# A change to a kernel

A Trainium2 kernel in Tile for eight cores. Each change is traced through the code before it is run; then its result is given, and at the end why.

## The inputs

From the reference program:

~~~python
D_MODEL = 1024
BATCH = 1
SEQ = 1024
DEPTH = 1
CTX_LEN = 256
GRID_W = 64
MIX_WIDTH = D_MODEL
POOL_WIDTH = MIX_WIDTH // 2
POOL_GROUPS = 4
POOL_GROUP_W = POOL_WIDTH // POOL_GROUPS
POOL_WINDOWS = (2, 4, 8, 16)
GLA_WIDTH = MIX_WIDTH - POOL_WIDTH
GLA_HEADS = 4
GLA_DV = GLA_WIDTH // GLA_HEADS
GLA_DK = GLA_DV // 2
GLA_QK = GLA_HEADS * GLA_DK
GATE_RANK = 16
GATE_NORM = 16.0
CHUNK = 32
N_EXPERTS = 16
N_GROUPS = 4
EXPERTS_PER_GROUP = N_EXPERTS // N_GROUPS
TOP_K = 2
D_EXPERT = D_MODEL // 2
MOE_BLOCK = 128
N_MOD = 6
EPS = 1e-6
IN_SPLITS = (POOL_WIDTH, POOL_WIDTH + GLA_QK, POOL_WIDTH + 2 * GLA_QK,
             POOL_WIDTH + 2 * GLA_QK + GLA_WIDTH, POOL_WIDTH + 2 * GLA_QK + 2 * GLA_WIDTH)
IN_WIDTH = IN_SPLITS[-1] + 2 * GATE_RANK
kernel_name = "hybrid_pool_gla_moe_prefix_dit"
_drawn_inputs = setup_float32
def setup_float32(seed: int = 0) -> dict:
    key = jax.random.key(0)
    ks = jax.random.split(key, 22)
    nrm = lambda kk, shape, scale: scale * jax.random.normal(kk, shape, jnp.float32)
    return {
        "x": nrm(ks[0], (BATCH, SEQ, D_MODEL), 1.0),
        "c": nrm(ks[1], (BATCH, D_MODEL), 1.0),
        "ctx": nrm(ks[2], (BATCH, CTX_LEN, D_MODEL), 1.0),
        "c_ctx": nrm(ks[3], (D_MODEL,), 1.0),
        "w_mod": nrm(ks[4], (DEPTH, D_MODEL, N_MOD * D_MODEL), 0.5 * D_MODEL ** -0.5),
        "b_mod": nrm(ks[5], (DEPTH, N_MOD * D_MODEL), 0.02),
        "norm1": 1.0 + nrm(ks[6], (DEPTH, D_MODEL), 0.05),
        "norm2": 1.0 + nrm(ks[7], (DEPTH, D_MODEL), 0.05),
        "w_in": nrm(ks[8], (DEPTH, D_MODEL, IN_WIDTH), D_MODEL ** -0.5),
        "w_gk2": nrm(ks[9], (DEPTH, 2, GATE_RANK, GLA_QK), GATE_RANK ** -0.5),
        "b_gk": nrm(ks[10], (DEPTH, 2, GLA_QK), 0.5),
        "w_pool": nrm(ks[11], (DEPTH, POOL_GROUPS, POOL_GROUP_W, POOL_GROUP_W), POOL_GROUP_W ** -0.5),
        "pool_scale": 1.0 + nrm(ks[12], (DEPTH, POOL_WIDTH), 0.1),
        "gla_gain": 1.0 + nrm(ks[13], (DEPTH, GLA_DV), 0.05),
        "w_out": nrm(ks[14], (DEPTH, MIX_WIDTH, D_MODEL), MIX_WIDTH ** -0.5),
        "w_router": nrm(ks[15], (D_MODEL, N_EXPERTS), D_MODEL ** -0.5),
        "router_bias": nrm(ks[16], (N_EXPERTS,), 0.01),
        "w1": nrm(ks[17], (DEPTH, N_EXPERTS, D_MODEL, D_EXPERT), D_MODEL ** -0.5),
        "w3": nrm(ks[18], (DEPTH, N_EXPERTS, D_MODEL, D_EXPERT), D_MODEL ** -0.5),
        "w2": nrm(ks[19], (DEPTH, N_EXPERTS, D_EXPERT, D_MODEL), D_EXPERT ** -0.5),
        "norm_f": 1.0 + nrm(ks[20], (D_MODEL,), 0.05),
    }
def setup_float32(seed=0):
    import zlib
    import numpy as np
    out = dict(_drawn_inputs(seed))
    spreads = {}
    factors = {'ctx': 4.025, 'c_ctx': 4.714, 'gla_gain': 3.256}
    for name, (base, spread) in spreads.items():
        noise = np.random.default_rng([zlib.crc32(name.encode()), seed]).standard_normal(out[name].shape)
        drawn = base * np.exp(spread * noise) if base else spread * noise
        out[name] = __import__('jax').numpy.asarray(drawn.astype(out[name].dtype))
    for name, factor in factors.items():
        out[name] = (out[name] * factor).astype(out[name].dtype)
    return out
def setup_inputs():
    return {k: jnp.asarray(v).astype(jnp.bfloat16) for k, v in setup_float32(0).items()}
~~~

## The kernel

This version passes the check below. Parts that the changes do not touch are left out, as marked.

~~~python
import numpy as np
import ml_dtypes
from concourse import mybir, bass
from concourse.libnrt import PhysicalAddress, get_dma_mask_from_physical, logical_to_physical_core_id
ALL = ("core_a", "core_b", "hbm")
GRP = [list(range(8))]
BF = mybir.dt.bfloat16
F32 = mybir.dt.float32
OP = mybir.AluOpType
AF = mybir.ActivationFunctionType
AX = mybir.AxisListType
CAP = 40
GROUPS = ((0, 16), (16, 16), (32, 8))
# ... lines 14 to 33 left out
def _tables():
# ... lines 35 to 37 left out
    ident = np.eye(128)
# ... lines 39 to 52 left out
    early = np.concatenate([ident, np.ones((128, 128))], 1)
# ... lines 54 to 68 left out
def kernel(tc, ins, outs):
    nc = tc.nc
    V, A, T, G, S = nc.vector, nc.scalar, nc.tensor, nc.gpsimd, nc.sync
    out = outs[0]
    early_np, late_np, rows_np, cols_np = _tables()
    early_d = nc.inline_tensor(early_np, name="early_tab")
    late_d = nc.inline_tensor(late_np, name="late_tab")
    rows_d = nc.inline_tensor(rows_np, name="rows_tab")
    cols_d = nc.inline_tensor(cols_np, name="cols_tab")
    def bc(ap, shape):
        return ap.to_broadcast(shape)
    def after(load, inst):
        tc.add_manual_dep(load.ins, inst.ins.name,
                          mybir.DependencyInfo(mybir.DependencyClass.Sync, mybir.DependencyReason.DATA),
                          reason="load issue order")
    NS = 2 * CAP
    with tc.sbuf_pool(name="rx", bufs=1) as rx, tc.sbuf_pool(name="sb", bufs=1) as sb, \
            tc.sbuf_pool(name="wk", bufs=1) as wk, tc.psum_pool(name="ps", bufs=8) as ps, tc.manual_schedule():
        def bank(shape, dt=F32, name="bank"):
            return ps.tile(shape, dt, tag="b", name=name)
        def warmup(n):
            w = bank([128, 256], name="wb")
            for _ in range(n):
                T.matmul(w[:], ident, early[:], start=True, stop=True)
        def sload(dst, src, eng=None):
            return (eng or S).dma_start(out=dst, in_=src)
        m1g = rx.tile([128, 8, 32], F32, name="m1g")
        m2g = rx.tile([128, 8, 32], F32, name="m2g")
        kvr = rx.tile([128, 8, 2, 2, 33], BF, name="kvr")
        snr = rx.tile([128, 8, 2, 32], BF, name="snr")
        ug = rx.tile([128, 8, 512], BF, name="ug")
# ... lines 100 to 103 left out
        def preload(func, src=None):
            A.activation(warm[:, 1:2], warm[:, 0:1] if src is None else src, func)
        preload(AF.Tanh)
        cp = sb.tile([2, 128], BF, name="cp")
        sload(cp[0:1, :], ins["c"][:, :])
        sload(cp[1:2, :], ins["c_ctx"][:].rearrange("(o p) -> o p", o=1), A)
        xt = sb.tile([128, 1024], BF, name="xt")
# ... lines 111 to 120 stand in the diff
        sload(vp[0:48, :], ins["b_mod"][0, :].rearrange("(a p) -> a p", p=128), G)
        sload(vp[48:56, :], ins["norm1"][0, :].rearrange("(a p) -> a p", p=128), G)
        sload(vp[56:64, :], ins["norm2"][0, :].rearrange("(a p) -> a p", p=128), G)
        sload(vp[64:68, :], ins["pool_scale"][0, :].rearrange("(a p) -> a p", p=128), G)
        winQK = sb.tile([128, 8, 512], BF, tag="W0", name="winQK")
        def load_win(lo, hi, tag, nm):
            t = winQK[:, :, lo - 512:hi - 512] if tag == "W0" else sb.tile([128, 8, hi - lo], BF, tag=tag, name="win" + nm)
            return t, sload(t[:], ins["w_in"][0, :, lo:hi].rearrange("(k p) f -> p k f", p=128))
        winR, _ = load_win(2048, 2080, "WR", "R")
# ... lines 130 to 134 left out
        winK, _ = load_win(768, 1024, "W0", "K")
        late = sb.tile([128, late_np.shape[1]], BF, name="late")
        KST = late[:, 0:256].rearrange("p (d f) -> p d f", d=2)
        KT = late[:, 256:1280].rearrange("p (d f) -> p d f", d=2)
        QT = late[:, 1280:1536].rearrange("p (d f) -> p d f", d=2)
        MASK = late[:, 1536:1792].rearrange("p (d f) -> p d f", d=2)
        TRI = KST[:, 1, :]
        IOTA = late[:, 1792:1792 + CAP]
        mhalf = sb.tile([128, 4], F32, name="mhalf")
# ... lines 144 to 149 stand in the diff
        for g in range(4):
            V.memset(w4[:, g:g + 1], 4.0 - g)
        gates = {}
        wm2 = sb.tile([128, 4096], BF, tag="wm2", name="wm2")
        rowt = sb.tile([128, 64], BF, name="rowt")
        colt = sb.tile([128, 5, 128], BF, name="colt")
        gainb = sb.tile([128, 128], BF, name="gainb")
        wpool = sb.tile([128, 4, 128], BF, name="wpool")
        wr = sb.tile([128, 8, 16], BF, name="wr")
# ... lines 159 to 182 stand in the diff
            free = list(cc.sems)
            def gather(dst, src_, pat, mode):
                r = free.pop(0)
                inc = cc.remote_dma_broadcast_einops(dst, src_, remote_sem=r, **{mode: pat})
                cc.wait_inc(r, inc, acquire=[dst])
            th0 = wk.tile([2, 128], F32, name="th0")
            A.activation(th0[:], cp[:], AF.Tanh, scale=0.5)
# ... lines 190 to 201 left out
            m1 = sb.tile([128, 32], F32, name="m1")
            m1i = V.tensor_copy(m1[:], pm1[:].rearrange("p a b -> p (a b)"))
            after(gates["m1"], m1i)
            gather(m1g[:], m1[:], "R p f -> S p R f", "repeat")
            def rstd_of(ss, n, width, nm):
                m = wk.tile([128, width], F32, name=nm + "_m")
                V.tensor_scalar(m[:], ss, 1.0 / n, 1e-6, OP.mult, OP.add)
                r = sb.tile([128, width], F32, name=nm)
# ... lines 210 to 217 stand in the diff
            rs1 = rstd_of(ss[:], 1024.0, 2, "rs1")
            xn = sb.tile([128, 1024], BF, tag="xn", name="xn")
            V.tensor_scalar(xn[:], xt[:], rs1[:, 0:1], None, OP.mult)
# ... lines 221 to 231 stand in the diff
            V.tensor_copy(vT[:], pv[:])
            bm, n1T, n2T, psT = vT[:, 0:48], vT[:, 48:56], vT[:, 56:64], vT[:, 64:68]
            pxr = bank([128, 8, 128], BF)
            for k in range(8):
                T.transpose(pxr[:, k, :], xt[:, k * 128:(k + 1) * 128], ident)
            warmup(16)
            m1r = wk.tile([128, 16, 2], F32, name="m1r")
            V.tensor_reduce(m1r[:].rearrange("p a b -> p (a b)"), m1g[:].rearrange("p r f -> p f r"), AX.X, OP.add)
            mA = sb.tile([128, 8, 2], F32, name="mA")
            mB = sb.tile([128, 8, 2], F32, name="mB")
            b1 = bc(bm[:, 0:16].rearrange("p (a o) -> p a o", o=1), [128, 16, 2])
            n1p = wk.tile([128, 8, 2], F32, name="n1p")
            V.scalar_tensor_tensor(n1p[:], b1[:, 8:16, :], 1.0, bc(n1T.rearrange("p (a o) -> p a o", o=1), [128, 8, 2]), OP.add, OP.mult)
# ... lines 245 to 270 stand in the diff
            spc = sb.tile([32, 512], BF, name="spc")
            A.activation(spx[:], plx[:], AF.Softplus, scale=-1.0)
# ... lines 273 to 338 stand in the diff
            V.tensor_copy(kT[:], pqk[:, 2:4, :])
            negi = sb.tile([128, 128], BF, name="negi")
# ... lines 341 to 352 stand in the diff
                pb = bank([128, 256])
# ... lines 354 to 392 stand in the diff
                    pp = bank([128, 2, 128])
                    for pair in range(2):
                        c4 = d * 2 + pair
                        for c in range(4):
                            T.matmul(pp[:, pair, c * 32:c * 32 + 32], kts[c4][64 * par:64 * par + 64, c, :],
                                     qts[c4][64 * par:64 * par + 64, 0, c * 32:c * 32 + 32], start=True, stop=True)
# ... lines 399 to 429 stand in the diff
                    for d in range(2):
                        T.matmul(po[par][:, pair, :], qts[d * 2 + pair][64 * par:64 * par + 64, 1, :],
                                 snr[64 * par:64 * par + 64, pair * 4:pair * 4 + 4, d, :], start=False, stop=(d == 1), skip_group_check=True)
            sso = sb.tile([128, 4], F32, name="sso")
            for par in range(2):
                for pair in range(2):
                    jk = wk.tile([128, 128], BF, name="jk")
# ... lines 437 to 442 stand in the diff
                    h = 2 * pair + par
                    V.scalar_tensor_tensor(gl[:, h, :], po[par][:, pair, :], rso[:, h:h + 1], gate[:, h, :], OP.mult, OP.mult)
            mixP = sb.tile([128, 4, 128], BF, name="mixP")
            mixG = sb.tile([128, 4, 128], BF, name="mixG")
# ... lines 447 to 470 left out
            for e in range(2):
                for i, nm in enumerate(("w1", "w3")):
                    t = sb.tile([128, 8, 512], BF, tag=wtag[2 * e + i], name=f"{nm}s{e}")
                    ld = sload(t[:], ins[nm][0, e, :, :].rearrange("(k p) f -> p k f", p=128))
                    if e == 1:
                        gates.setdefault("x", ld)
                    w13s.append(t)
                t = sb.tile([128, 4, 1024], BF, tag=("wm2", "rowm")[e], name=f"w2s{e}")
# ... lines 479 to 505 stand in the diff
                for dch in range(8):
                    for c in range(4):
                        T.matmul(py[dch // 4][:, dch % 4, :], wouth[dch // 4][:, half * 4 + c, (dch % 4) * 128:(dch % 4 + 1) * 128], mx[:, c, :],
                                 start=(half == 0 and c == 0 and dch % 4 == 0), stop=(half == 1 and c == 3), skip_group_check=True)
            x2T = [wk.tile([128, 4, 128], F32, tag=("f2k", "f2k2")[i], name=f"x2T{i}") for i in range(2)]
            sq = [sb.tile([128, 4, 128], BF, tag="xn", name="sq0"), sb.tile([128, 4, 128], BF, tag="cn", name="sq1")]
            x2b = [sb.tile([128, 4, 128], BF, name=f"x2b{i}") for i in range(2)]
            for hf in range(2):
# ... lines 514 to 520 stand in the diff
                T.matmul(plg[:], x2T[k // 4][:, k % 4, :], wr2[:, k, :], start=(k == 0), stop=(k == 7))
            pss = bank([128, 1])
            for k in range(8):
                T.matmul(pss[:], sq[k // 4][:, k % 4, :], ones[:, 0:1], start=(k == 0), stop=(k == 7))
            rs2 = rstd_of(pss[:], 1024.0, 1, "rs2")
            x2n = [sb.tile([128, 512], BF, name=f"x2n{i}") for i in range(2)]
# ... lines 527 to 538 stand in the diff
            V.tensor_tensor(prs[:, :, 0:3], sbz[:, :, 0:3], sbz[:, :, 1:4], OP.add)
            V.tensor_tensor(prs[:, :, 3:5], sbz[:, :, 0:2], sbz[:, :, 2:4], OP.add)
            V.tensor_tensor(prs[:, :, 5:6], sbz[:, :, 0:1], sbz[:, :, 3:4], OP.add)
            gsc = wk.tile([128, 4], F32, name="gsc")
            V.tensor_reduce(gsc[:], prs[:], AX.X, OP.max)
            gmax = wk.tile([128, 1], F32, name="gmax")
# ... lines 545 to 554 left out
            V.tensor_tensor(v16[:], sbz[:], bc(gm[:], [128, 4, 4]), OP.add)
            m8 = wk.tile([128, 8], F32, name="m8")
            V.max(m8[:], v16[:].rearrange("p a b -> p (a b)"))
            V.tensor_copy(rp[:, 0:2], m8[:, 0:2])
            vr = wk.tile([128, 4, 4], F32, name="vr")
            V.match_replace(vr[:].rearrange("p a b -> p (a b)"), rp[:], v16[:].rearrange("p a b -> p (a b)"), BIG)
# ... lines 561 to 567 stand in the diff
            V.scalar_tensor_tensor(posm[:], ppos[:], 1.0, self_, OP.add, OP.mult)
            P = [sb.tile([128, 8, CAP], BF, tag=f"kt{b}", name=f"P{b}") for b in range(2)]
            for b in range(2):
                V.tensor_tensor(P[b][:], bc(IOTA.rearrange("p (o f) -> p o f", o=1), [128, 8, CAP]),
                                bc(posm[:, b * 8:b * 8 + 8].rearrange("p (e o) -> p e o", o=1), [128, 8, CAP]), OP.is_equal)
            warmup(8)
            xsend = [sb.tile([128, 8, 4 * NS], BF, tag=f"xs{i}", name=f"xsend{i}") for i in range(2)]
            for hf in range(2):
                for kk in range(4):
                    k = hf * 4 + kk
                    for b in range(2):
                        pd = bank([128, 4, NS])
                        T.matmul(pd[:].rearrange("p a b -> p (a b)"), x2n[hf][:, kk * 128:(kk + 1) * 128],
                                 P[b][:].rearrange("p e f -> p (e f)"), start=True, stop=True)
                        dst = xsend[hf][:, b * 4:b * 4 + 4, kk * NS:(kk + 1) * NS]
                        if b == 0:
                            V.tensor_scalar(dst, pd[:], A2[:, k:k + 1], sx2[:, k:k + 1], OP.mult, OP.add)
                        else:
                            xi = A.activation(dst, pd[:], AF.Identity, bias=sx2[:, k:k + 1], scale=A2[:, k:k + 1])
# ... lines 587 to 626 stand in the diff
                for hc in range(4):
                    p1 = bank([128, 8, CAP])
                    p3 = bank([128, 8, CAP])
                    for k in range(8):
                        T.matmul(p1[:], w13s[2 * e][:, k, hc * 128:(hc + 1) * 128], xe[k // 4][:, k % 4, e], start=(k == 0), stop=(k == 7))
                    for k in range(8):
                        T.matmul(p3[:], w13s[2 * e + 1][:, k, hc * 128:(hc + 1) * 128], xe[k // 4][:, k % 4, e], start=(k == 0), stop=(k == 7))
                    s1 = wk.tile([128, 8, CAP], BF, name=f"s1{hc % 2}")
# ... lines 635 to 640 stand in the diff
                        pyy = bank([8 * n, 512])
                        for hc in range(4):
                            T.matmul(pyy[:], hTt[j][:, hc].rearrange("p r a -> p (r a)"), w2s[e][:, hc, hf * 512:(hf + 1) * 512], start=(hc == 0), stop=(hc == 3))
                        V.tensor_tensor(ysend[:, hf * 512:(hf + 1) * 512], pyy[:], gx2b[0:8 * n, hf * 512:(hf + 1) * 512], OP.mult)
                    gather(yrt[e][j][:], ysend[:], "R (S a) f -> S (R a) f", "rearrange")
        with tc.collective(replica_groups=GRP, shared_outs=[og[0][:], og[1][:]], sems=2, stream="fin") as cc:
            p3s = [bank([128, 512], name="p3a"), bank([128, 512], name="p3b")]
            ssf = sb.tile([128, 2], F32, name="ssf")
            pn = [wk.tile([128, 512], F32, tag="f2k", name="pn0"), wk.tile([128, 512], F32, tag="f2k2", name="pn1")]
# ... lines 650 to 667 left out
            for arm in tc.SwitchCoreId([mybir.EngineType.Pool]):
# ... lines 669 to 673 left out
                if rank == 0:
                    cc.wait_entry_barrier(synchronizes=[])
                    n = sum(bin(get_dma_mask_from_physical(phys(q), me)).count("1") for q in range(1, 8))
                    for i in range(2):
                        cc.wait_inc(cc.sems[i], n, acquire=[og[i][:]], expected_ns=1500)
                else:
                    pa = PhysicalAddress.from_phys(phys(0), node_id=arm.node_id_4)
                    for i in range(2):
                        cc.remote_dma(og[i][:, rank, :], ot[i][:], remote_sem=cc.sems[i], pid=pa.pnc, routing_id=pa.rid,
# ... lines 683 to 688 left out
~~~

## The check

Each version is built for the chip and then run in the instruction-level simulator with its race detector on. The run must end, and the outputs must be finite and agree with the reference within bounds. A version can fail by a data race, a semaphore race, a deadlock, NaN or inf, wrong values, a read of memory that it has not written, or a refusal by the build. The simulator fills memory that was never written with NaN and refuses most reads of bytes that still belong to an earlier tile. Tile gives a tile its slot at its first write; tiles of one tag take their slots in the order in which the code first writes them, while other ready work may be reordered; a deadlock over slots is found when the kernel is built.

## Change 1, to the kernel above

~~~diff
--- before.py
+++ after.py
@@ -111,10 +111,10 @@
         sload(xt[:], ins["x"][0, :, :])
         wm1 = sb.tile([128, 2048], BF, tag="wm1", name="wm1")
         sload(wm1[:], ins["w_mod"][0, :, 0:2048])
+        early = sb.tile([128, 256], BF, name="early")
+        sload(early[:], early_d[:, :], A)
         ct = sb.tile([32, 1024], BF, name="ct")
         sload(ct[:], ins["ctx"][0, :, :], A)
-        early = sb.tile([128, 256], BF, name="early")
-        sload(early[:], early_d[:, :], A)
         ident = early[:, 0:128]
         ones = early[:, 128:256]
         vp = sb.tile([68, 128], BF, name="vp")
@@ -144,6 +144,10 @@
         V.memset(mhalf[:], -0.5)
         onesf = sb.tile([128, 128], F32, name="onesf")
         V.memset(onesf[:], 1.0)
+        ss = sb.tile([128, 2], F32, name="ss")
+        V.memset(ss[:], 1.0)
+        rT = sb.tile([33, 160], BF, name="rT")
+        V.memset(rT[32:33, :], 1.0)
         rp = sb.tile([128, 8], F32, name="rp")
         V.memset(rp[:], -BIG)
         w4 = sb.tile([128, 4], F32, name="w4")
@@ -159,24 +163,22 @@
         rbias = sb.tile([128, 16], BF, name="rbias")
         wouth = [sb.tile([128, 8, 512], BF, tag=f"og{i}", name=f"wout{i}") for i in range(2)]
         normfb = sb.tile([128, 1024], BF, name="normfb")
+        pid = S.partition_id()
+        gates["m1"] = sload(rowt[:], rows_d[bass.ds(pid, 1), :, :].rearrange("o p f -> (o p) f"))
+        sload(colt[:], cols_d[:, :].rearrange("p (g f) -> p g f", g=5))
         winV, ld = load_win(1024, 1536, "W1", "V")
-        gates["m1"] = ld
         sload(late[:, 0:256], late_d[:, 0:256])
-        pid = S.partition_id()
-        sload(rowt[:], rows_d[bass.ds(pid, 1), :, :].rearrange("o p f -> (o p) f"))
-        sload(colt[:], cols_d[:, :].rearrange("p (g f) -> p g f", g=5))
         winU, _ = load_win(0, 512, "W2", "U")
         winQ, _ = load_win(512, 768, "W0", "Q")
         sload(late[:, 256:], late_d[:, 256:])
         sload(gainb[:], ins["gla_gain"][0:1, :].to_broadcast([128, 128]))
         sload(rbias[:], ins["router_bias"][:].rearrange("(o e) -> o e", o=1).to_broadcast([128, 16]))
-        winG, gates["kv"] = load_win(1536, 2048, "W3", "G")
+        gates["kv"] = sload(wm2[:], ins["w_mod"][0, :, 2048:6144])
         sload(wpool[:], ins["w_pool"][0, :, :, :].rearrange("g c d -> c g d"))
-        sload(wm2[:], ins["w_mod"][0, :, 2048:6144])
         sload(wr[:], ins["w_router"][:, :].rearrange("(k p) f -> p k f", p=128))
+        winG, gates["m2"] = load_win(1536, 2048, "W3", "G")
         for q in range(4):
-            ld = sload(wouth[q // 2][:, :, (q % 2) * 256:(q % 2 + 1) * 256], ins["w_out"][0, :, q * 256:(q + 1) * 256].rearrange("(k p) f -> p k f", p=128))
-            gates.setdefault("m2", ld)
+            sload(wouth[q // 2][:, :, (q % 2) * 256:(q % 2 + 1) * 256], ins["w_out"][0, :, q * 256:(q + 1) * 256].rearrange("(k p) f -> p k f", p=128))
         with tc.collective(replica_groups=GRP, sems=7 + 2 * NJ,
                            shared_outs=[m1g[:], m2g[:], kvr[:], snr[:], ug[:], xrecv[0][:], xrecv[1][:],
                                         *[y[:] for ys in yrt for y in ys]]) as cc:
@@ -210,8 +212,6 @@
                 G.tensor_tensor(r[:], m[:], mhalf[:, 0:width], OP.pow)
                 return r
             junk = wk.tile([128, 1024], BF, tag="junk", name="junk")
-            ss = sb.tile([128, 2], F32, name="ss")
-            V.memset(ss[:], 1.0)
             A.activation(junk[:], xt[:], AF.Square, accum_out=ss[:, 0:1])
             junk2 = wk.tile([32, 1024], BF, tag="junk2", name="junk2")
             V.scalar_tensor_tensor(junk2[:], ct[:], 1.0, ct[:], OP.mult, OP.mult, accum_out=ss[0:32, 1:2])
@@ -221,11 +221,12 @@
             cn = sb.tile([32, 1024], BF, tag="cn", name="cn")
             V.tensor_scalar(cn[:], ct[:], rs1[0:32, 1:2], None, OP.mult)
             warmup(10)
-            px = [bank([128, 4, 160], BF, name=f"px{i}") for i in range(2)]
+            px = [bank([128, 4, 128], BF, name=f"px{i}") for i in range(2)]
+            pcx = bank([128, 8, 32], BF, name="pcx")
             for k in range(8):
                 T.transpose(px[k % 2][:, k // 2, 0:128], xn[:, k * 128:(k + 1) * 128], ident)
             for k in range(8):
-                T.transpose(px[k % 2][:, k // 2, 128:160], cn[:, k * 128:(k + 1) * 128], ident[0:32, 0:32])
+                T.transpose(pcx[:, k, :], cn[:, k * 128:(k + 1) * 128], ident[0:32, 0:32])
             pv = bank([128, 68], F32)
             T.matmul(pv[:], vp[:], ident[0:68, 0:68], start=True, stop=True)
             vT = sb.tile([128, 68], F32, name="vT")
@@ -245,26 +246,29 @@
             V.tensor_tensor(mA[:], m1r[:, 8:16, :], bc(n1T.rearrange("p (a o) -> p a o", o=1), [128, 8, 2]), OP.mult)
             V.tensor_tensor(mA[:], mA[:], n1p[:], OP.add)
             V.tensor_tensor(mB[:], m1r[:, 0:8, :], b1[:, 0:8, :], OP.add)
-            hTk = []
-            for k in range(8):
-                h = sb.tile([128, 160], BF, name=f"hT{k}")
-                pk_ = px[k % 2][:, k // 2, :]
-                for v, sl in enumerate((slice(0, 128), slice(128, 160))):
-                    if k % 2 == 0:
-                        V.tensor_scalar(h[:, sl], pk_[:, sl], mA[:, k, v:v + 1], mB[:, k, v:v + 1], OP.mult, OP.add)
-                    else:
-                        A.activation(h[:, sl], pk_[:, sl], AF.Identity, bias=mB[:, k, v:v + 1], scale=mA[:, k, v:v + 1])
-                hTk.append(h)
+            hx = []
+            for k in range(8):
+                h = sb.tile([128, 128], BF, name=f"hx{k}")
+                pk_ = px[k % 2][:, k // 2, 0:128]
+                if k % 2 == 0:
+                    V.tensor_scalar(h[:], pk_, mA[:, k, 0:1], mB[:, k, 0:1], OP.mult, OP.add)
+                else:
+                    A.activation(h[:], pk_, AF.Identity, bias=mB[:, k, 0:1], scale=mA[:, k, 0:1])
+                hx.append(h)
+            hcf = wk.tile([128, 8, 32], F32, tag="junk2", name="hcf")
+            V.tensor_tensor(hcf[:], pcx[:], bc(mA[:, :, 1:2], [128, 8, 32]), OP.mult)
+            hc_ = sb.tile([128, 8, 32], BF, name="hc_")
+            V.tensor_tensor(hc_[:], hcf[:], bc(mB[:, :, 1:2], [128, 8, 32]), OP.add)
+            xT = sb.tile([128, 8, 128], BF, name="xT")
             pr = bank([32, 160])
             for k in range(8):
-                T.matmul(pr[:], winR[:, k, :], hTk[k][:], start=(k == 0), stop=(k == 7))
-            rT = sb.tile([33, 160], BF, name="rT")
-            V.memset(rT[32:33, :], 1.0)
-            xT = sb.tile([128, 8, 128], BF, name="xT")
-            V.tensor_copy(rT[0:32, :], pr[:])
-            V.tensor_copy(xT[:], pxr[:])
+                T.matmul(pr[:, 0:128], winR[:, k, :], hx[k][:], start=(k == 0), stop=(k == 7))
+            V.tensor_copy(rT[0:32, 0:128], pr[:, 0:128])
             plx = bank([128, 512])
             T.matmul(plx[:], rT[:, 0:128], w2g[:], start=True, stop=True)
+            for k in range(8):
+                T.matmul(pr[:, 128:160], winR[:, k, :], hc_[:, k, :], start=(k == 0), stop=(k == 7))
+            V.tensor_copy(rT[0:32, 128:160], pr[:, 128:160])
             plc = bank([32, 512])
             T.matmul(plc[:], rT[:, 128:160], w2g[:], start=True, stop=True)
             spx = sb.tile([128, 512], BF, name="spx")
@@ -273,66 +277,78 @@
             A.activation(spc[:], plc[:], AF.Softplus, scale=-1.0)
             preload(AF.Exp, spc[0:1, 0:1])
             rowm = sb.tile([128, 64, 64], BF, tag="rowm", name="rowm")
-            def row_matrices(g):
+            for g in range(4):
                 G.tensor_tensor(rowm[:, g * 16:g * 16 + 16, :], bc(colt[:, 4:5, 0:64], [128, 16, 64]),
                                 bc(rowt[:, g * 16:g * 16 + 16].rearrange("p (a o) -> p a o", o=1), [128, 16, 64]), OP.mult)
-            for g in range(2):
-                row_matrices(g)
-            pkc = bank([32, 256])
+            pkvc = bank([128, 6, 32])
+            for m in range(2):
+                for k in range(8):
+                    T.matmul(pkvc[:, m, :], winQK[:, k, 256 + m * 128:384 + m * 128], hc_[:, k, :], start=(k == 0), stop=(k == 7))
             pkx = bank([128, 256])
             for k in range(8):
-                T.matmul(pkx[:], hTk[k][:, 0:128], winK[:, k, :], start=(k == 0), stop=(k == 7))
-            for k in range(8):
-                T.matmul(pkc[:], hTk[k][:, 128:160], winK[:, k, :], start=(k == 0), stop=(k == 7))
+                T.matmul(pkx[:], hx[k][:], winQK[:, k, 256:512], start=(k == 0), stop=(k == 7))
             kvs = sb.tile([128, 8, 2, 2, 33], BF, name="kvs")
             kvw = kvs[:].rearrange("p (a q) x d c -> p x d a q c", a=2)
+            pe = [bank([n, 2, 256], name=f"pe{n}") for n in (128, 32)]
+            for x_, (sp, n) in enumerate(((spx, 128), (spc, 32))):
+                for d in range(2):
+                    T.matmul(pe[x_][:, d, :], KST[0:n, d, 0:n], sp[:, d * 256:(d + 1) * 256], start=True, stop=True)
             ptot = bank([128, 2, 4])
             for x_, (sp, n) in enumerate(((spx, 128), (spc, 32))):
                 for c4 in range(4):
                     T.matmul(ptot[:, x_, c4:c4 + 1], sp[:, c4 * 128:(c4 + 1) * 128], ones[0:n, 0:1], start=True, stop=True)
-            khs = []
-            for x_, (n, sp, pk_) in enumerate(((128, spx, pkx), (32, spc, pkc))):
-                pe = bank([n, 2, 256])
-                for d in range(2):
-                    T.matmul(pe[:, d, :], KST[0:n, d, 0:n], sp[:, d * 256:(d + 1) * 256], start=True, stop=True)
+            eks = []
+            for x_, n in enumerate((128, 32)):
                 ek = wk.tile([n, 2, 256], BF, tag=("ea0", "ek1")[x_], name=f"ek{x_}")
-                A.activation(ek[:], pe[:], AF.Exp, scale=-1.0 / 16.0)
-                kh = wk.tile([n, 2, 256], BF, tag=("ea1", "kh1")[x_], name=f"kh{x_}")
-                V.tensor_tensor(kh[:], ek[:], bc(pk_[:].rearrange("p (o f) -> p o f", o=1), [n, 2, 256]), OP.mult)
-                khs.append(kh)
+                A.activation(ek[:], pe[x_][:], AF.Exp, scale=-1.0 / 16.0)
+                eks.append(ek)
             for x_ in range(2):
                 A.activation(kvw[:, x_, :, :, :, 32],
                              bc(ptot[:, x_, :].rearrange("p (d a o) -> p d a o", d=2, o=1), [128, 2, 2, 4]), AF.Exp, scale=-1.0 / 16.0)
-            pvx = bank([128, 512])
-            pvc = bank([32, 512])
-            for k in range(8):
-                T.matmul(pvx[:], hTk[k][:, 0:128], winV[:, k, :], start=(k == 0), stop=(k == 7))
-            for k in range(8):
-                T.matmul(pvc[:], hTk[k][:, 128:160], winV[:, k, :], start=(k == 0), stop=(k == 7))
-            vx = sb.tile([128, 512], BF, name="vx")
-            vc = sb.tile([32, 512], BF, name="vc")
-            V.tensor_copy(vx[:], pvx[:])
-            A.copy(vc[:], pvc[:])
-            for x_, vv in enumerate((vx, vc)):
-                pk = bank([128, 4, 128])
-                for c4 in range(4):
-                    d, pair = c4 // 2, c4 % 2
+            khx = wk.tile([128, 2, 256], BF, tag="ea1", name="khx")
+            V.tensor_tensor(khx[:], eks[0][:], bc(pkx[:].rearrange("p (o f) -> p o f", o=1), [128, 2, 256]), OP.mult)
+            for m in range(4):
+                for k in range(8):
+                    T.matmul(pkvc[:, 2 + m, :], winV[:, k, m * 128:m * 128 + 128], hc_[:, k, :], start=(k == 0), stop=(k == 7))
+            kvcT = sb.tile([128, 6, 32], BF, name="kvcT")
+            V.tensor_copy(kvcT[:], pkvc[:])
+            pvx = [bank([128, 256], name=f"pvx{i}") for i in range(2)]
+            vx = [sb.tile([128, 256], BF, name=f"vx{i}") for i in range(2)]
+            for a in range(2):
+                for k in range(8):
+                    T.matmul(pvx[a][:], hx[k][:], winV[:, k, a * 256:(a + 1) * 256], start=(k == 0), stop=(k == 7))
+                if a == 0:
+                    pkt = bank([32, 6, 128], BF)
+                    for m in range(6):
+                        T.transpose(pkt[:, m, :], kvcT[:, m, :], ident)
+                    vc = sb.tile([32, 512], BF, name="vc")
+                    khc = wk.tile([32, 2, 256], BF, tag="kh1", name="khc")
+                    V.tensor_tensor(khc[:], eks[1][:], bc(pkt[:, 0:2, :].rearrange("p (o a) f -> p o (a f)", o=1), [32, 2, 256]), OP.mult)
+                    A.copy(vc[:], pkt[:, 2:6, :].rearrange("p a f -> p (a f)"))
+            V.tensor_copy(vx[0][:], pvx[0][:])
+            A.copy(vx[1][:], pvx[1][:])
+            def vsl(h):
+                return vx[h // 2][:, (h % 2) * 128:(h % 2) * 128 + 128]
+            def state(x_, a):
+                pk = bank([128, 2, 128], name="pk")
+                for d in range(2):
                     for par in range(2):
-                        h = pair * 2 + par
-                        T.matmul(pk[64 * par:64 * par + 64, c4, :], khs[x_][:, d, h * 64:h * 64 + 64], vv[:, h * 128:(h + 1) * 128], start=True, stop=True)
-                dst = kvs[:, :, x_, :, 0:32].rearrange("p s d c -> p d s c")
-                sr = pk[:].rearrange("p (d a) (q c) -> p d (a q) c", d=2, c=32)
-                if x_ == 0:
-                    V.tensor_copy(dst, sr)
-                else:
-                    kvi = A.copy(dst, sr)
+                        h = a * 2 + par
+                        kh_ = (khx, khc)[x_]
+                        T.matmul(pk[64 * par:64 * par + 64, d, :], kh_[:, d, h * 64:h * 64 + 64],
+                                 vsl(h) if x_ == 0 else vc[:, h * 128:(h + 1) * 128], start=True, stop=True)
+                dst = kvs[:, a * 4:a * 4 + 4, x_, :, 0:32].rearrange("p q d c -> p d q c")
+                sr = pk[:].rearrange("p d (q c) -> p d q c", c=32)
+                return V.tensor_copy(dst, sr) if a == 0 else A.copy(dst, sr)
+            for x_, a in ((1, 0), (1, 1), (0, 0), (0, 1)):
+                kvi = state(x_, a)
             after(gates["kv"], kvi)
             gather(kvr[:].rearrange("p r x d c -> p r (x d c)"), kvs[:].rearrange("p r x d c -> p r (x d c)"), "R p S f -> S p R f", "rearrange")
+            V.tensor_copy(xT[:], pxr[:])
             pqk = bank([128, 4, 128])
             for m in range(4):
-                wq = (winQ, winK)[m // 2]
                 for k in range(8):
-                    T.matmul(pqk[:, m, :], wq[:, k, (m % 2) * 128:(m % 2) * 128 + 128], hTk[k][:, 0:128], start=(k == 0), stop=(k == 7))
+                    T.matmul(pqk[:, m, :], winQK[:, k, m * 128:m * 128 + 128], hx[k][:], start=(k == 0), stop=(k == 7))
             qT = sb.tile([128, 2, 128], BF, name="qT")
             kT = sb.tile([128, 2, 128], BF, name="kT")
             A.activation(qT[:], pqk[:, 0:2, :], AF.Copy, scale=0.125)
@@ -341,12 +357,10 @@
             V.tensor_scalar(negi[:], ident, -1.0, None, OP.mult)
             pu = bank([128, 512])
             for k in range(8):
-                T.matmul(pu[:], hTk[k][:, 0:128], winU[:, k, :], start=(k == 0), stop=(k == 7))
+                T.matmul(pu[:], hx[k][:], winU[:, k, :], start=(k == 0), stop=(k == 7))
             u = sb.tile([128, 512], BF, name="u")
             A.copy(u[:], pu[:])
-            row_matrices(2)
-            row_matrices(3)
-            kts, qts = [], []
+            kts, qts, eas = [], [], []
             for c4 in range(4):
                 d, pair = c4 // 2, c4 % 2
                 pa = bank([128, 512])
@@ -354,39 +368,50 @@
                 T.matmul(pa[:], spx[:, c4 * 128:(c4 + 1) * 128], KT[:, d, :], start=True, stop=True)
                 T.matmul(pb[:, 0:128], spx[:, c4 * 128:(c4 + 1) * 128], QT[:, d, :], start=True, stop=True)
                 T.matmul(pb[:, 128:256], spx[:, c4 * 128:(c4 + 1) * 128], MASK[:, d, :], start=True, stop=True)
-                ea = wk.tile([128, 4, 128], BF, name=f"ea{c4 % 2}")
-                eb = wk.tile([128, 2, 128], BF, name=f"eb{c4 % 2}")
+                ea = wk.tile([128, 4, 128], BF, name=f"ea{c4}")
+                eb = wk.tile([128, 2, 128], BF, name=f"eb{c4}")
                 A.activation(ea[:], pa[:].rearrange("p (c f) -> p c f", c=4), AF.Exp, scale=-1.0 / 16.0)
                 A.activation(eb[:], pb[:].rearrange("p (c f) -> p c f", c=2), AF.Exp, scale=-1.0 / 16.0)
+                eas.append((ea, eb))
+            af = sb.tile([128, 8, 4], F32, name="af")
+            V.tensor_copy(af[:], kvr[:].rearrange("p r x d c -> p r (x d) c")[:, :, :, 32])
+            sst_ = [[sb.tile([128, 32], F32, name=f"st{d}{i}") for i in range(2)] for d in range(2)]
+            sns = sb.tile([128, 8, 2, 32], BF, name="sns")
+            sf = sb.tile([128, 2, 8, 32], F32, name="sf")
+            gtmp = sb.tile([128, 32], F32, name="gtmp")
+            def chain_step(d, o, p_, a_, kv_):
+                if d == 0:
+                    V.scalar_tensor_tensor(o, p_, a_, kv_, OP.mult, OP.add)
+                else:
+                    G.tensor_tensor(gtmp[:], p_, bc(a_, [128, 32]), OP.mult)
+                    G.tensor_tensor(o, gtmp[:], kv_, OP.add)
+            order = [list(range(8)), list(range(7, -1, -1))]
+            prev = [kvr[:, order[d][0], 1, d, 0:32] for d in range(2)]
+            for i in range(1, 8):
+                for d in range(2):
+                    n = order[d][i]
+                    o = sst_[d][i % 2][:] if i < 7 else sf[:, d, order[d][0], :]
+                    chain_step(d, o, prev[d], af[:, n, 2 + d:3 + d], kvr[:, n, 1, d, 0:32])
+                    prev[d] = o
+            for i in range(7):
+                for d in range(2):
+                    n = order[d][i]
+                    o = sf[:, d, order[d][i + 1], :]
+                    chain_step(d, o, prev[d], af[:, n, d:d + 1], kvr[:, n, 0, d, 0:32])
+                    prev[d] = o
+            A.copy(sns[:, :, 0, :], sf[:, 0])
+            V.tensor_copy(sns[:, :, 1, :], sf[:, 1])
+            gather(snr[:].rearrange("p r d c -> p r (d c)"), sns[:].rearrange("p r d c -> p r (d c)"), "R p S f -> S p R f", "rearrange")
+            gather(ug[:], u[:], "R p f -> S p R f", "repeat")
+            for c4 in range(4):
+                pair = c4 % 2
+                ea, eb = eas[c4]
                 kt = sb.tile([128, 4, 128], BF, name=f"kt{c4}")
                 qt = sb.tile([128, 2, 128], BF, name=f"qt{c4}")
                 V.tensor_tensor(kt[:], ea[:], bc(kT[:, pair:pair + 1, :], [128, 4, 128]), OP.mult)
                 V.tensor_tensor(qt[:], eb[:], bc(qT[:, pair:pair + 1, :], [128, 2, 128]), OP.mult)
                 kts.append(kt)
                 qts.append(qt)
-            af = sb.tile([128, 8, 4], F32, name="af")
-            V.tensor_copy(af[:], kvr[:].rearrange("p r x d c -> p r (x d) c")[:, :, :, 32])
-            sst_ = [[sb.tile([128, 32], F32, name=f"st{d}{i}") for i in range(2)] for d in range(2)]
-            sns = sb.tile([128, 8, 2, 32], BF, name="sns")
-            sf = sb.tile([128, 2, 8, 32], F32, name="sf")
-            order = [list(range(8)), list(range(7, -1, -1))]
-            prev = [kvr[:, order[d][0], 1, d, 0:32] for d in range(2)]
-            for i in range(1, 8):
-                for d in range(2):
-                    n = order[d][i]
-                    o = sst_[d][i % 2][:] if i < 7 else sf[:, d, order[d][0], :]
-                    V.scalar_tensor_tensor(o, prev[d], af[:, n, 2 + d:3 + d], kvr[:, n, 1, d, 0:32], OP.mult, OP.add)
-                    prev[d] = o
-            for i in range(7):
-                for d in range(2):
-                    n = order[d][i]
-                    o = sf[:, d, order[d][i + 1], :]
-                    V.scalar_tensor_tensor(o, prev[d], af[:, n, d:d + 1], kvr[:, n, 0, d, 0:32], OP.mult, OP.add)
-                    prev[d] = o
-            A.copy(sns[:, :, 0, :], sf[:, 0])
-            V.tensor_copy(sns[:, :, 1, :], sf[:, 1])
-            gather(snr[:].rearrange("p r d c -> p r (d c)"), sns[:].rearrange("p r d c -> p r (d c)"), "R p S f -> S p R f", "rearrange")
-            gather(ug[:], u[:], "R p f -> S p R f", "repeat")
             sTs = {}
             for d in range(2):
                 for par in range(2):
@@ -399,31 +424,18 @@
                     sT = sb.tile([128, 2, 128], BF, name=f"sT{d}{par}")
                     V.tensor_tensor(sT[:], pp[:], bc(MASK[:, d:d + 1, :], [128, 2, 128]), OP.mult)
                     sTs[d, par] = sT
-            pg = bank([128, 512])
-            for k in range(8):
-                T.matmul(pg[:], hTk[k][:, 0:128], winG[:, k, :], start=(k == 0), stop=(k == 7))
-            w13s = []
-            wtag = ("W0", "W1", "W2", "W3")
-            thg = wk.tile([128, 512], F32, tag="f2k", name="thg")
-            A.activation(thg[:], pg[:], AF.Tanh, scale=0.5)
-            sg = wk.tile([128, 512], F32, tag="f2k2", name="sg")
-            V.scalar_tensor_tensor(sg[:], thg[:], 1.0, pg[:], OP.add, OP.mult)
-            gate = sb.tile([128, 4, 128], BF, name="gate")
-            V.scalar_tensor_tensor(gate[:], sg[:].rearrange("p (h f) -> p h f", h=4), 0.5,
-                                   bc(gainb[:].rearrange("p (o f) -> p o f", o=1), [128, 4, 128]), OP.mult, OP.mult)
             pm2 = bank([128, 32])
             for c in range(32):
                 T.matmul(pm2[:, c:c + 1], wm2[:, c * 128:(c + 1) * 128], cT[:, 0:1], start=True, stop=True)
             m2 = sb.tile([128, 32], F32, name="m2")
             after(gates["m2"], V.tensor_copy(m2[:], pm2[:]))
             gather(m2g[:], m2[:], "R p f -> S p R f", "repeat")
-            warmup(8)
             po = [bank([128, 2, 128], name="po0"), bank([128, 2, 128], name="po1")]
             for par in range(2):
                 for pair in range(2):
                     h = pair * 2 + par
                     for d in range(2):
-                        T.matmul(po[par][:, pair, :], sTs[d, par][:, pair, :], vx[:, h * 128:(h + 1) * 128],
+                        T.matmul(po[par][:, pair, :], sTs[d, par][:, pair, :], vsl(h),
                                  start=(d == 0 and pair == 0), stop=False, skip_group_check=True)
             for par in range(2):
                 for pair in range(2):
@@ -437,6 +449,47 @@
                     acc = sso[:, 2 * pair + par:2 * pair + par + 1]
                     A.activation(jk[:], po[par][:, pair, :], AF.Square, accum_out=acc)
             rso = rstd_of(sso[:], 128.0, 4, "rso")
+            m2v = sb.tile([128, 32], F32, name="m2v")
+            V.tensor_reduce(m2v[:], m2g[:].rearrange("p r f -> p f r"), AX.X, OP.add)
+            V.tensor_tensor(m2v[:], m2v[:], bm[:, 16:48], OP.add)
+            gx1, sx2, gx2 = m2v[:, 0:8], m2v[:, 8:16], m2v[:, 24:32]
+            A2 = sb.tile([128, 8], F32, name="A2")
+            V.scalar_tensor_tensor(A2[:], m2v[:, 16:24], 1.0, n2T, OP.add, OP.mult)
+            wrf = sb.tile([128, 8, 16], F32, name="wrf")
+            V.tensor_copy(wrf[:], wr[:])
+            wr2 = sb.tile([128, 8, 16], F32, name="wr2")
+            V.tensor_tensor(wr2[:], wrf[:], bc(A2[:].rearrange("p (k o) -> p k o", o=1), [128, 8, 16]), OP.mult)
+            plb = bank([1, 16])
+            for k in range(8):
+                T.matmul(plb[:], sx2[:, k:k + 1], wrf[:, k, :], start=(k == 0), stop=(k == 7))
+            lbr = sb.tile([1, 16], F32, name="lbr")
+            V.tensor_copy(lbr[:], plb[:])
+            plbb = bank([128, 16])
+            T.matmul(plbb[:], onesf[0:1, :], lbr[:], start=True, stop=True)
+            lb = sb.tile([128, 16], F32, name="lb")
+            V.tensor_copy(lb[:], plbb[:])
+            rb5 = sb.tile([128, 4, 4], F32, name="rb5")
+            V.tensor_scalar(rb5[:].rearrange("p a b -> p (a b)"), rbias[:], 0.5, None, OP.add)
+            gx2b = sb.tile([128, 1024], F32, tag="wm1", name="gx2b")
+            for hf in range(2):
+                pgb = bank([128, 512])
+                for k in range(4):
+                    gd = wk.tile([128, 128], F32, name=f"gd{k % 2}")
+                    V.tensor_scalar(gd[:], ident, gx2[:, hf * 4 + k:hf * 4 + k + 1], None, OP.mult)
+                    T.matmul(pgb[:, k * 128:(k + 1) * 128], onesf[:], gd[:], start=True, stop=True)
+                A.copy(gx2b[:, hf * 512:(hf + 1) * 512], pgb[:])
+            pg = bank([128, 512])
+            for k in range(8):
+                T.matmul(pg[:], hx[k][:], winG[:, k, :], start=(k == 0), stop=(k == 7))
+            w13s = []
+            wtag = ("W0", "W1", "W2", "W3")
+            thg = wk.tile([128, 512], F32, tag="f2k", name="thg")
+            A.activation(thg[:], pg[:], AF.Tanh, scale=0.5)
+            sg = wk.tile([128, 512], F32, tag="f2k2", name="sg")
+            V.scalar_tensor_tensor(sg[:], thg[:], 1.0, pg[:], OP.add, OP.mult)
+            gate = sb.tile([128, 4, 128], BF, name="gate")
+            V.scalar_tensor_tensor(gate[:], sg[:].rearrange("p (h f) -> p h f", h=4), 0.5,
+                                   bc(gainb[:].rearrange("p (o f) -> p o f", o=1), [128, 4, 128]), OP.mult, OP.mult)
             gl = sb.tile([128, 4, 128], BF, name="gl")
             for par in range(2):
                 for pair in range(2):
@@ -479,27 +532,6 @@
                 sload(t[:], ins["w2"][0, e, :, :].rearrange("(k p) f -> p k f", p=128))
                 w2s.append(t)
             sload(normfb[:], ins["norm_f"][:].rearrange("(o e) -> o e", o=1).to_broadcast([128, 1024]))
-            m2v = sb.tile([128, 32], F32, name="m2v")
-            V.tensor_reduce(m2v[:], m2g[:].rearrange("p r f -> p f r"), AX.X, OP.add)
-            V.tensor_tensor(m2v[:], m2v[:], bm[:, 16:48], OP.add)
-            gx1, sx2, gx2 = m2v[:, 0:8], m2v[:, 8:16], m2v[:, 24:32]
-            A2 = sb.tile([128, 8], F32, name="A2")
-            V.scalar_tensor_tensor(A2[:], m2v[:, 16:24], 1.0, n2T, OP.add, OP.mult)
-            wrf = sb.tile([128, 8, 16], F32, name="wrf")
-            V.tensor_copy(wrf[:], wr[:])
-            wr2 = sb.tile([128, 8, 16], F32, name="wr2")
-            V.tensor_tensor(wr2[:], wrf[:], bc(A2[:].rearrange("p (k o) -> p k o", o=1), [128, 8, 16]), OP.mult)
-            plb = bank([1, 16])
-            for k in range(8):
-                T.matmul(plb[:], sx2[:, k:k + 1], wrf[:, k, :], start=(k == 0), stop=(k == 7))
-            lbr = sb.tile([1, 16], F32, name="lbr")
-            V.tensor_copy(lbr[:], plb[:])
-            plbb = bank([128, 16])
-            T.matmul(plbb[:], onesf[0:1, :], lbr[:], start=True, stop=True)
-            lb = sb.tile([128, 16], F32, name="lb")
-            V.tensor_copy(lb[:], plbb[:])
-            rb5 = sb.tile([128, 4, 4], F32, name="rb5")
-            V.tensor_scalar(rb5[:].rearrange("p a b -> p (a b)"), rbias[:], 0.5, None, OP.add)
             py = [bank([128, 4, 128], name="py0"), bank([128, 4, 128], name="py1")]
             for half in range(2):
                 mx = (mixP, mixG)[half]
@@ -514,7 +546,9 @@
                 for kk in range(4):
                     dch = hf * 4 + kk
                     V.scalar_tensor_tensor(x2T[hf][:, kk, :], py[hf][:, kk, :], gx1[:, dch:dch + 1], xT[:, dch, :], OP.mult, OP.add)
-                A.activation(sq[hf][:], x2T[hf][:], AF.Square)
+                for q in range(2):
+                    A.activation(sq[hf][:, 2 * q:2 * q + 2, :], x2T[hf][:, 2 * q:2 * q + 2, :], AF.Square)
+            for hf in range(2):
                 A.copy(x2b[hf][:], x2T[hf][:])
             plg = bank([128, 16])
             for k in range(8):
@@ -527,12 +561,12 @@
             pxt = [bank([128, 512], BF, name=f"pxt{i}") for i in range(2)]
             for k in range(8):
                 T.transpose(pxt[k // 4][:, (k % 4) * 128:(k % 4 + 1) * 128], x2b[k // 4][:, k % 4, :], ident)
-            for hf in range(2):
-                A.activation(x2n[hf][:], pxt[hf][:], AF.Copy, scale=rs2[:, 0:1])
             z = wk.tile([128, 16], F32, name="z")
             V.scalar_tensor_tensor(z[:], plg[:], rs2[:, 0:1], lb[:], OP.mult, OP.add)
             s0 = wk.tile([128, 4, 4], F32, name="s0")
             A.activation(s0[:].rearrange("p a b -> p (a b)"), z[:], AF.Tanh, scale=0.5)
+            for hf in range(2):
+                A.activation(x2n[hf][:], pxt[hf][:], AF.Copy, scale=rs2[:, 0:1])
             sbz = sb.tile([128, 4, 4], F32, name="sbz")
             V.scalar_tensor_tensor(sbz[:], s0[:], 0.5, rb5[:], OP.mult, OP.add)
             prs = wk.tile([128, 4, 6], F32, name="prs")
@@ -561,7 +595,7 @@
             sel = sb.tile([128, 4, 4], BF, name="sel")
             V.scalar_tensor_tensor(sel[:], vr[:], 0.5 * BIG, bc(gs[:], [128, 4, 4]), OP.is_gt, OP.mult)
             self_ = sel[:].rearrange("p a b -> p (a b)")
-            warmup(24)
+            warmup(20)
             ppos = bank([128, 16])
             T.matmul(ppos[:], TRI, self_, start=True, stop=True)
             posm = sb.tile([128, 16], BF, name="posm")
@@ -587,40 +621,10 @@
                 if hf == 1:
                     after(gates["x"], xi)
                 gather(xrecv[hf][:], xsend[hf][:], "R p S f -> S p R f", "rearrange")
-            gx2b = sb.tile([128, 1024], F32, name="gx2b")
-            for hf in range(2):
-                pgb = bank([128, 512])
-                for k in range(4):
-                    gd = wk.tile([128, 128], F32, name=f"gd{k % 2}")
-                    V.tensor_scalar(gd[:], ident, gx2[:, hf * 4 + k:hf * 4 + k + 1], None, OP.mult)
-                    T.matmul(pgb[:, k * 128:(k + 1) * 128], onesf[:], gd[:], start=True, stop=True)
-                A.copy(gx2b[:, hf * 512:(hf + 1) * 512], pgb[:])
-            s1_ = wk.tile([128, 16], F32, name="s1_")
-            V.tensor_scalar(s1_[:], s0[:].rearrange("p a b -> p (a b)"), 0.5, 0.5, OP.mult, OP.add)
-            wsel = sb.tile([128, 16], F32, name="wsel")
-            V.tensor_tensor(wsel[:], s1_[:], self_, OP.mult)
-            wsum = wk.tile([128, 1], F32, name="wsum")
-            V.tensor_reduce(wsum[:], wsel[:], AX.X, OP.add)
-            wrec = wk.tile([128, 1], F32, name="wrec")
-            V.reciprocal(wrec[:], wsum[:])
-            wn = sb.tile([128, 16], BF, name="wn")
-            V.tensor_scalar(wn[:], wsel[:], wrec[:, 0:1], None, OP.mult)
-            PT = []
-            for e in range(2):
-                for j, (c0, n) in enumerate(GROUPS):
-                    pw = sb.tile([128, 8, n], BF, name=f"Pw{e}{j}")
-                    for b in range(2):
-                        V.tensor_tensor(pw[:, b * 4:b * 4 + 4, :], P[b][:].rearrange("p (r e) c -> p e r c", e=2)[:, e, :, c0:c0 + n],
-                                        bc(wn[:].rearrange("p (r e a) -> p e r a", e=2, a=1)[:, e, b * 4:b * 4 + 4, :], [128, 4, n]), OP.mult)
-                    ppt = bank([8 * n, 128], BF)
-                    T.transpose(ppt[:], pw[:].rearrange("p r a -> p (r a)"), ident)
-                    t = sb.tile([8 * n, 128], BF, name=f"PT{e}{j}")
-                    A.copy(t[:], ppt[:])
-                    PT.append(t)
-            warmup(16)
+            warmup(12)
             og = [sb.tile([128, 8, 512], BF, tag=f"og{i}", name=f"og{i}") for i in range(2)]
             for i in range(2):
-                V.memset(og[i][:], 0.0)
+                G.memset(og[i][:], 0.0)
             for e in range(2):
                 xe = [xrecv[hf][:].rearrange("p r (k e c) -> p k e r c", k=4, e=2) for hf in range(2)]
                 hTt = [sb.tile([128, 4, 8, n], BF, name=f"hTt{e}{c0}") for c0, n in GROUPS]
@@ -635,6 +639,29 @@
                     A.activation(s1[:], p1[:], AF.Silu)
                     for j, (c0, n) in enumerate(GROUPS):
                         V.tensor_tensor(hTt[j][:, hc], s1[:, :, c0:c0 + n], p3[:, :, c0:c0 + n], OP.mult)
+                if e == 0:
+                    s1_ = wk.tile([128, 16], F32, name="s1_")
+                    V.tensor_scalar(s1_[:], s0[:].rearrange("p a b -> p (a b)"), 0.5, 0.5, OP.mult, OP.add)
+                    wsel = sb.tile([128, 16], F32, name="wsel")
+                    V.tensor_tensor(wsel[:], s1_[:], self_, OP.mult)
+                    wsum = wk.tile([128, 1], F32, name="wsum")
+                    V.tensor_reduce(wsum[:], wsel[:], AX.X, OP.add)
+                    wrec = wk.tile([128, 1], F32, name="wrec")
+                    V.reciprocal(wrec[:], wsum[:])
+                    wn = sb.tile([128, 16], BF, name="wn")
+                    V.tensor_scalar(wn[:], wsel[:], wrec[:, 0:1], None, OP.mult)
+                    PT = []
+                    for e_ in range(2):
+                        for j, (c0, n) in enumerate(GROUPS):
+                            pw = sb.tile([128, 8, n], BF, name=f"Pw{e_}{j}")
+                            for b in range(2):
+                                V.tensor_tensor(pw[:, b * 4:b * 4 + 4, :], P[b][:].rearrange("p (r e) c -> p e r c", e=2)[:, e_, :, c0:c0 + n],
+                                                bc(wn[:].rearrange("p (r e a) -> p e r a", e=2, a=1)[:, e_, b * 4:b * 4 + 4, :], [128, 4, n]), OP.mult)
+                            ppt = bank([8 * n, 128], BF)
+                            T.transpose(ppt[:], pw[:].rearrange("p r a -> p (r a)"), ident)
+                            t = sb.tile([8 * n, 128], BF, name=f"PT{e_}{j}")
+                            A.copy(t[:], ppt[:])
+                            PT.append(t)
                 for j, (c0, n) in enumerate(GROUPS):
                     ysend = sb.tile([8 * n, 1024], BF, tag=f"ys{j}", name=f"ysend{e}{j}")
                     for hf in range(2):
~~~

### Trace

**1. Hunks, in the diff's order.**
- The `early` load moves ahead of `ct` on the scalar queue.
- `ss` and `rT` are allocated, and their ones written, near the top.
- The sync-queue loads are reordered. `gates["m1"]` is now the `rowt` load, `gates["kv"]` the `wm2` load and `gates["m2"]` the `winG` load.
- `px` shrinks to 128 columns, and the context transposes go to a new bank, `pcx`.
- `hTk` becomes `hx` (x tokens) and `hc_` (context). `pr` is filled in two column groups.
- Context K and V are computed transposed in `pkvc`, copied to `kvcT`, and transposed back through `pkt`. `vx` becomes two tiles, `state` makes four `pk` banks, and `xT` is copied later.
- `ea` and `eb` get four tags each. The backward chain moves to Pool through `gtmp`. The `kt`/`qt` products move after the chain.
- `pg` and the gate move behind `pm2`. The `m2v` block and `gx2b` (tag `wm1`) move up.
- `sq` is halved and `x2n` moves after `s0`. The `og` memsets go to Pool. The `wn`/`PT` block moves into `e == 0`.

**2. Do the gates close a cycle?** `after(load, inst)` calls `add_manual_dep(load.ins, inst.ins.name, ...)`. Its direction is not defined in the printed lines, so both readings need testing.
- If the load waits for the instruction, every later sync-queue load waits as well.
- m1: `rowt` waits for `m1i`. That needs `pm1`, and `wm1` and `cp` are loaded before `rowt`. The lines building `pm1` are left out.
- kv: `wm2` waits for `kvi`, the last `A.copy` in `state(0, 1)`. Its inputs include `winQK` columns 256:512, `winV`, `winR` and `KST` (`late[:, 0:256]`), all issued before `wm2`. Printed work ahead of `kvi` on PE, Vector or Scalar uses none of `wm2`, `wpool`, `wr`, `winG` or `wout`.
- m2: `winG` waits for the `m2` copy. That reads `pm2`, made from `wm2`, which is issued before `winG`. The old `pg` stood ahead of `pm2` on PE and would have closed a cycle here, but the diff puts `pg` after the `m2` gather.
- If instead the instruction waits for the load, each load precedes its instruction and is held by nothing later.

Neither reading gives a cycle.

**3. Are the rearranged inputs complete?**
- `px[k % 2][:, k // 2, 0:128]` fills 2 × 4 blocks. `hx0` reads `px0` block 0, `hx3` reads `px1` block 1 and `hx7` reads `px1` block 3.
- `pcx` is [128, 8, 32] BF, 512 bytes, and each `k` writes its 32 columns.
- `hcf` multiplies by `mA[:, :, 1:2]` and `hc_` adds `mB[:, :, 1:2]`, the same variant 1 as the removed loop. Only one operand is in PSUM.
- `hcf` is 1024 bytes in the `junk2` slot, which held 2048. `junk2` has no printed reader after its accumulation.

**4. Does the split `pr` read an unwritten part or collide?** The PE order is `pr[:, 0:128]`, then `plx`, then `pr[:, 128:160]`. `plx` needs `rT[0:32, 0:128]`, so the Vector read of the bank is finished before the second group writes. The second `start=True` clears bits, not data, as the Trainium skill's PSUM page says, and the first group is already complete. Row 32 of `rT` is set by the early memset across all 160 columns.

**5. Context K and V.**
- `pkvc` is 6 × 32 fp32 columns. m = 0, 1 take `winQK` columns 256:384 and 384:512, and slots 2 to 5 take the four 128-column blocks of `winV`. Each group runs k = 0..7 to completion before the next, so clearing bits loses no sum.
- `pkt` is 6 × 128 BF, 1536 bytes, with even unit-step runs. Block m holds channels m*128 onward for 32 tokens.
- `khc` reads blocks 0:2 as 256 channels broadcast over d, and `vc` reads 2:6 as 512. Both match the old layouts. K gains one bf16 rounding.

**6. State indices.** For a = 0, heads 0 and 1 come from `vx[0]`. For a = 1, heads 2 and 3 come from `vx[1]` columns 0:128 and 128:256. `dst` is `kvs[:, a*4:a*4+4, x_, :, 0:32]` in p d q c order, and `sr` splits 128 into q = 4, c = 32. That is the old (a q) order. The four calls cover both x_ and both a, and column 32 comes from `ptot`. All of `kvs` is therefore written before its gather.

**7. Can the eight banks run out?** `pxr` now stays live until the `xT` copy after the kv gather.
- At the peak `pxr`, `pkvc`, `pkx`, `pe128`, `pe32` and `ptot` make six, and `pvx0` seven. `pkt` needs `kvcT`, whose copy frees `pkvc`. `pvx1` makes eight even if `pkx`, both `pe` and `ptot` were still held, and their readers wait on no later PE work.
- At the `pe` pair, `spx` and `spc` have already been read out of `plx` and `plc`.
- Would strict rotation give `pe32` the slot of `pxr` and deadlock? Slots come from a free pool at first write, so a long-lived tile holds only its own.
- Later, `po0` and `po1` stay live across `plb`, `plbb`, two `pgb` and `pg`, which is seven even with none freed.

**8. Reused SBUF slots.**
- `ek0` uses `ea0` and `khx` uses `ea1`, 1024 bytes each. The later `ea0` and `ea1` wait for the `khx` product and the state matmuls, which are earlier on their engines.
- `gx2b` is 4096 bytes in `wm1`, also 4096, and `wm1` served `pm1` long before.
- Growth is 2048 for `ea`, 1024 for `eb`, 384 for `kvcT` and 128 for `gtmp`. The old `gx2b` slot gives back 4096, while `hx` plus `hc_` equals the old `hTk`. Space does not grow.

**9. The Pool chain.** `gtmp` is F32 and only d = 1 uses it.
- At i = 1, n is 6 and `prev` is `kvr[:, 7, 1, 1]`. At i = 4, n is 3. At i = 7, n is 0 and the output is `sf[:, 1, 7]`.
- The second loop then writes `sf` entries 6 down to 0, so all eight are written before `sns`.
- All operands are in SBUF. The Trainium skill's GPSIMD page warns about reads from another core's partitions, but each step stays in its own partition, and Tile orders the `gtmp` reuse.

**10. Collective order.** Gathers pop semaphores in the order m1, kv, sn, ug, m2, x0, x1, then y, the same on every core and still 7 + 2·NJ. The `m2g` reduction follows its own gather, and no core waits for m2 before sending it. The Pool memset of `og` waits for the `wout` readers, done by then. `og` is written before the `fin` collective declares it shared, so Tile can order its ready signal behind the memset.

**11. Late moves.**
- `m2v`, `A2`, `wr2`, `lb` and `rb5` are defined before their uses, and `wr` is loaded before `winG`.
- The `PT` block uses `e_`, so the outer `e` survives, and `j`, `n` are rebound by the next loop. `P` is still in `kt0` and `kt1`, with no later owner printed.
- `thg` and `sg` still precede `x2T` in `f2k` and `f2k2`. Both halves of `sq` are written before `pss`.
- No printed use of `hTk`, `khs` or the old `vx` slice remains.

**12. Weighing.** No fault was met. The riskiest new access is the longer hold on `pxr` together with the moved gates. It closes on `V.tensor_copy(xT[:], pxr[:])`, which no earlier bank needs, and on `pg` being placed after the `m2` copy. Unseen lines and slot behaviour leave some doubt. The forecast is a pass.

Verdict before the run: it passes the check (chance of passing: 85 in 100).

### Result

The version passed the check.

## Why change 1 passed

A near version read memory that it had not written, or went out of bounds:

~~~text
concourse.bass_interp.WorkerFailure: Worker process crashed during simulation: 1 (exit code 1), 2 (exit code 1), 3 (exit code 1), 4 (exit code 1), 5 (exit code 1), 6 (exit code 1), 7 (exit code 1), 8 (exit code 1)
Worker 1 raised RuntimeError: Attempt to read data for sbuf tensor yrecv00_115 (id: 13) accessed memory that's uninitialized
(The other workers' errors are in this exception's `raised`, and on stderr.)
~~~

From that version to this one:

~~~diff
--- before.py
+++ after.py
@@ -652,13 +652,13 @@
                     V.tensor_scalar(wn[:], wsel[:], wrec[:, 0:1], None, OP.mult)
                     PT = []
-                    for e in range(2):
+                    for e_ in range(2):
                         for j, (c0, n) in enumerate(GROUPS):
-                            pw = sb.tile([128, 8, n], BF, name=f"Pw{e}{j}")
+                            pw = sb.tile([128, 8, n], BF, name=f"Pw{e_}{j}")
                             for b in range(2):
-                                V.tensor_tensor(pw[:, b * 4:b * 4 + 4, :], P[b][:].rearrange("p (r e) c -> p e r c", e=2)[:, e, :, c0:c0 + n],
-                                                bc(wn[:].rearrange("p (r e a) -> p e r a", e=2, a=1)[:, e, b * 4:b * 4 + 4, :], [128, 4, n]), OP.mult)
+                                V.tensor_tensor(pw[:, b * 4:b * 4 + 4, :], P[b][:].rearrange("p (r e) c -> p e r c", e=2)[:, e_, :, c0:c0 + n],
+                                                bc(wn[:].rearrange("p (r e a) -> p e r a", e=2, a=1)[:, e_, b * 4:b * 4 + 4, :], [128, 4, n]), OP.mult)
                             ppt = bank([8 * n, 128], BF)
                             T.transpose(ppt[:], pw[:].rearrange("p r a -> p (r a)"), ident)
-                            t = sb.tile([8 * n, 128], BF, name=f"PT{e}{j}")
+                            t = sb.tile([8 * n, 128], BF, name=f"PT{e_}{j}")
                             A.copy(t[:], ppt[:])
                             PT.append(t)
~~~

The change moves the `PT` block inside the outer `for e in range(2)`, between the code that fills `hTt` and the code that consumes it. After that block the outer body still uses `e` in `w2s[e]`, the `ysend{e}{j}` name and `gather(yrt[e][j][:], ysend[:], ...)`.

In the near version the inner loop was also `for e in range(2)`. Python has one `e` per function, so on the first trip it is 1 when the inner loop ends. Both trips then send to `yrt[1][j]`, the first with `w2s[1]`. Nothing is ever gathered into `yrt[0][j]`.

The message fits: `sbuf tensor yrecv00_115 ... uninitialized`. The definition of `yrt` is left out, so that `yrecv00` is `yrt[0][0]` is likely, from the name. The reader is not named.

The differing lines rename only the inner index to `e_`, in the loop header, the `Pw` and `PT` names and the two slices. The outer `e` then stays 0 on the first trip, `yrt[0][j]` gets its three gathers, and `PT` keeps its order. In the kernel before the change the same inner `for e` stood ahead of the outer loop, which rebound `e`; position alone protected it. The rule is Python's loop scoping, read from the code.

On a chip. No chip run of this version is shown, and a pass in the simulator leaves that open.

The trace in hindsight. The forecast was right. Step 11 decided it: "The `PT` block uses `e_`, so the outer `e` survives". That is the exact line the near version lacked, though step 12 ranked the hold on `pxr` as riskiest instead. Recounted: growth of 2048 + 1024 + 384 + 128 = 3584 bytes against 4096 given back, eight banks at the peak, seven across `pgb` and `pg`, and the chain's indices 6, 3 and 0. Step 2 left the direction of `add_manual_dep` open and rested on unprinted `pm1` lines; the pass shows no cycle in the built program, without settling that direction. The pass also settles step 7's doubt about slots for this build.

To carry over. When a block with its own loop is moved into another loop's body, check that its loop variables do not rebind an outer index that later lines of that body still use, here to pick a weight and a gather destination.
